# Hybrid layer: convolution, attention, linear attention, feed-forward and mLSTM branches

A Trainium2 kernel in raw Bass, and a series of changes to it. Each change is traced through the code, then its result is given.

Activations for 256 tokens of width 1024 stay in SBUF in `H`, while weight slabs stream from HBM through `raw` into high and low parts, `whi` and `wlo`, and `seg_f` forms each product as three matmuls accumulated in a PSUM bank. Each engine has a `Queue` with one semaphore; the tokens that its calls return are passed as `after` lists, and `wait` skips any value that the queue has already seen. Side work, such as the attention, convolution and gating branches, is written as Python generators that `side()` advances between matmul groups, drawing PSUM banks from the five-bank pool `MISC`. Scratch comes from the two `t512` buffers of `tmp()`, with `tuse` keeping the tokens of the last users of each. `Sum` squares pairs of `H` rows on Scalar and adds them on Vector; with `lag=True` each pair's addition is put off to the next `add`.

## The inputs

The reference program's inputs, by name, type and shape:

~~~text
x: float32 [1, 256, 1024]
p: float32 [1, 1, 256, 256]
norm1_g: float32 [1, 1024]
w_in: float32 [1, 1024, 5136]
sg_ln_g: float32 [1, 512]
sg_ln_b: float32 [1, 512]
sg_w: float32 [1, 4, 128, 128]
sg_b: float32 [1, 4, 128]
gla_w_a2: float32 [1, 16, 256]
gla_b_a: float32 [1, 256]
gla_norm_g: float32 [1, 512]
att_rel_bias: float32 [1, 8, 320]
conv_dw_w: float32 [1, 31, 512]
conv_dw_b: float32 [1, 512]
conv_ln_g: float32 [1, 512]
conv_ln_b: float32 [1, 512]
w_branch: float32 [1, 4, 512, 1024]
w_gate: float32 [1, 4, 1024, 1024]
b_gate: float32 [1, 4, 1024]
w_out: float32 [1, 1024, 1024]
norm2_g: float32 [1, 1024]
w_ff1: float32 [1, 1024, 4096]
w_ff2: float32 [1, 4096, 1024]
norm3_g: float32 [1, 1024]
w_ple_gate: float32 [1, 1024, 1024]
b_ple_gate: float32 [1, 1024]
w_ple: float32 [1, 256, 1024]
final_g: float32 [1024]
c_2: float32 [1, 1024]
positions_2: int32 [1, 256]
ada_w_2: float32 [1, 1024, 6144]
ada_b_2: float32 [1, 6144]
norm1_g_2: float32 [1, 1024]
norm2_g_2: float32 [1, 1024]
normf_g_2: float32 [1024]
w_in_2: float32 [1, 1024, 5640]
b_in_2: float32 [1, 5640]
conv_w_2: float32 [1, 4, 1024]
conv_b_2: float32 [1, 1024]
m_norm_g_2: float32 [1, 512]
p_mlstm_2: float32 [1, 512, 1024]
p_moba_2: float32 [1, 512, 1024]
w_out_2: float32 [1, 1024, 1024]
w_gate_2: float32 [1, 1024, 2816]
w_up_2: float32 [1, 1024, 2816]
w_down_2: float32 [1, 2816, 1024]
~~~

## The kernel

This version passes the check below. Parts that the changes do not touch are left out, as marked.

~~~python
from contextlib import ExitStack
import numpy as np
import concourse.bass as bass
from concourse import mybir
F32 = mybir.dt.float32
F32R = mybir.dt.float32r
I32 = mybir.dt.int32
ALU = mybir.AluOpType
ACT = mybir.ActivationFunctionType
AXX = mybir.AxisListType.X
D = 1024
T = 256
KD = 8
SLAB = 8
NRAW = 5
NHL = 4
POOLS = 80
TAPS = (3, 40, 5)
EPS = 1e-6
NEG = -1e30
FF2 = 2816
NF2 = FF2 // 128
TWO_PI = 6.283185307179586
# ... lines 24 to 62 left out
LIMIT = {("w_in", 2560): 2576, ("w_in_2", 2048): 2056}
def n_units():
    n = 0
    for kind, w, lead, c0, m, k in plan():
        n += m * k if kind == "F" else (m // 128) * k
    return n
def n_slabs():
    return -(-n_units() // SLAB)
# ... lines 71 to 79 left out
MATS = {"U": 0, "I": 128, "TRI": 256, "RT": 384, "IND": 512, "CM": 514}
NMAT = 514 + 384
def build(nc, A, out):
    ctx = ExitStack()
    COFF, NCOL = columns()
    PLAN = plan()
    NS = n_slabs()
    with ctx:
        def sem(name):
            return ctx.enter_context(nc.semaphore(name))
        def sb(name, shape, dt=F32, c=ctx):
            return c.enter_context(nc.sbuf_tensor(name, shape, dt))
        class Queue:
            def __init__(self, name, engine):
                self.name, self.e, self.sem, self.n, self.seen = name, engine, sem("s_" + name), 0, {}
            def wait(self, toks):
# ... lines 96 to 99 left out
                for key, (s, v) in need.items():
                    if self.seen.get(key, 0) < v:
                        self.seen[key] = v
                        self.e.wait_ge(s, v)
            def __call__(self, fn, after=(), inc=True):
                self.wait(after)
                i = fn(self.e)
# ... lines 107 to 111 left out
            @property
            def last(self):
                return (self.name, self.sem, self.n)
        PE, V, S = Queue("pe", nc.tensor), Queue("dve", nc.vector), Queue("act", nc.scalar)
        G, SP = Queue("pool", nc.gpsimd), Queue("sp", nc.sync)
        class Ring:
            def __init__(self, name, n):
                self.name, self.sems, self.k, self.n = name, [sem(f"{name}{i}") for i in range(n)], [0] * n, n
            def load(self, slot, dst, src, after=(), q=None):
                q = q or SP
                q.wait(after)
                s = self.sems[slot]
                q.e.dma_start(dst, src).then_inc(s, 16)
                self.k[slot] += 1
                return (f"{self.name}{slot}", s, 16 * self.k[slot])
        once = [0]
        def load(dst, src, after=(), q=None):
            once[0] += 1
            return Ring(f"ld{once[0]}_", 1).load(0, dst, src, after, q)
        def fence(toks, queues):
            for q in queues:
                q.wait(toks)
        raw = sb("raw", [128, NRAW, SLAB * 128])
        whi = sb("whi", [128, NHL, SLAB * 128], F32R)
        wlo = sb("wlo", [128, NHL, SLAB * 128], F32R)
        cols = sb("cols", [128, NCOL])
        mats = sb("mats", [128, NMAT])
        ones = sb("ones", [128, 128])
        cosT = sb("cosT", [128, T])
        sinT = sb("sinT", [128, T])
        H = sb("H", [128, KD, T])
        Ahi = sb("Ahi", [128, KD, T], F32R)
        Alo = sb("Alo", [128, KD, T], F32R)
        mod = sb("mod", [128, 48])
        modg = sb("modg", [128, 24])
        t512 = [sb(f"t512_{i}", [128, 512]) for i in range(2)]
        nrm = sb("nrm", [128, 5 * T])
        acc, std, rbc, rbc2 = nrm[:, 0:2 * T], nrm[:, 2 * T:3 * T], nrm[:, 3 * T:4 * T], nrm[:, 4 * T:5 * T]
        banks = [ctx.enter_context(nc.psum_tensor(f"bank{i}", [128, 512], F32)) for i in range(8)]
        class Pool:
            def __init__(self, bs):
                self.free = [(b, []) for b in bs]
            def get(self):
                assert self.free, "no bank is free"
                return self.free.pop(0)
            def put(self, b, toks):
                self.free.append((b, list(toks)))
        MAIN, MISC = Pool(banks[0:3]), Pool(banks[3:8])
        def col(name, i=0, p=slice(0, 128)):
            return cols[p, COFF[name] + i:COFF[name] + i + 1]
        def mat(name, n=128):
            return mats[:, MATS[name]:MATS[name] + n]
# ... lines 164 to 168 left out
        def stream_dma(upto):
            while state["dma"] < min(upto, NS):
                s = state["dma"]
                old = s - NRAW
                if s == 0:
                    for q in range(4):
                        c = slice(q * 256, q * 256 + 256)
                        arr[q, 0] = load(raw[:, 0, c], A["stream"][0][:, c])
                    state["dma"] = 1
                    continue
                arr[s] = rawring.load(s % NRAW, raw[:, s % NRAW, :], A["stream"][s],
                                      [hit[old], lot[old]] if old >= 0 else [])
                state["dma"] += 1
# ... lines 182 to 211 left out
        def stream_conv(upto):
            stream_hi(upto)
            stream_lo(upto)
        def unit(n=1):
# ... lines 216 to 220 left out
            assert o + n <= SLAB
            PE.wait([hit[s], lot[s]] if s else [hit[o // 2, 0], lot[o // 2, 0]])
            state["unit"] += n
            sl = slice(o * 128, (o + n) * 128)
            return whi[:, s % NHL, sl], wlo[:, s % NHL, sl], s, (o + n == SLAB)
        def mm(o, l, r, start, stop, inc=False, after=(), chk=False):
            return PE(lambda e: e.matmul(o, l, r, start=start, stop=stop, skip_group_check=chk), after, inc)
        HOP = "hop"
        side_tasks = []
        tick = [0]
        def aside(g, period=2):
            side_tasks.append((g, period))
        def side():
            tick[0] += 1
            stream_lo(state["conv"])
            stream_hi(state["unit"] // SLAB + NHL)
            due = [t for t in side_tasks if tick[0] % t[1] == 0]
            while due:
                for t in list(due):
                    r = next(t[0], "end")
                    if r == "end":
                        side_tasks.remove(t)
                    if r != HOP:
                        due.remove(t)
        def drain_side():
            while side_tasks:
                side()
        class X:
            def __init__(self, hi, lo, k):
                n = k // len(hi)
                self.hi = [hi[i // n][:, i % n, :] for i in range(k)]
                self.lo = [lo[i // n][:, i % n, :] for i in range(k)]
                self.k, self.tok = k, [[] for _ in range(k)]
        def seg_f(x, n, evac):
            kind, wn, lead, c0, m, K = PLAN[state["seg"]]
            state["seg"] += 1
            assert (kind, m, K) == ("F", n, x.k), (PLAN[state["seg"] - 1], n, x.k)
            for p in range(-(-n // 2)):
                b, free = MAIN.get()
                nt = min(2, n - 2 * p)
                for k in range(K):
                    for j in range(nt):
                        o = b[:, j * T:(j + 1) * T]
                        hi, lo, s, endslab = unit()
                        xh, xl = x.hi[k], x.lo[k]
                        mm(o, hi, xl, j == 0 and k == 0, False, after=list(x.tok[k]) + (free if k == 0 else []),
                           chk=True)
                        mm(o, lo, xh, False, False, chk=True)
                        last = k == K - 1
                        tk = mm(o, hi, xh, False, last and j == nt - 1, inc=endslab or last, chk=True)
                        if endslab:
                            slab_pe[s] = tk
                            if not (last and j == nt - 1):
                                side()
                MAIN.put(b, evac(p, b, nt, tk))
                side()
# ... lines 277 to 300 left out
        def split(src, hi, lo, after, heng=None, leng=None):
            heng, leng = heng or S, leng or V
            if heng is S:
                a = S(lambda e: e.activation(hi, src, ACT.Copy), after)
            else:
                a = heng(lambda e: e.tensor_copy(hi, src), after)
            b = leng(lambda e: e.tensor_tensor(lo, src, hi.bitcast(F32), ALU.subtract), list(after) + [a])
            return [a, b]
        h0 = [load(H[:, 0:2, :], A["xT"][:, 0:2, :])]
        g1_t = load(cols[:, 0:8], A["cols"][:, 0:8])
        stream_dma(1)
        h0 += [load(H[:, 2 * p:2 * p + 2, :], A["xT"][:, 2 * p:2 * p + 2, :]) for p in range(1, 4)]
        SP_c = load(cols[:, 8:NCOL], A["cols"][:, 8:NCOL])
        stream_dma(3)
        m_tok = load(mats[:, :], A["mats"])
        stream_dma(NRAW)
        ones_t = V(lambda e: e.memset(ones[:, :], 1.0))
        state["seg"] = 0
        tflip = [0]
        def tmp():
            tflip[0] ^= 1
            return t512[tflip[0]]
        tuse = {}
        class Sum:
            def __init__(self, a=acc, gain=None):
                self.n, self.t, self.a, self.gain, self.left = 0, None, a[:, 0:T], gain, None
            def add(self, p, tok, t=None, lag=False):
                t = tmp() if t is None else t
                old = [tok] + tuse.get(id(t), [])
                if self.gain is None:
                    q = [S(lambda e: e.activation(t[:, :], H[:, 2 * p:2 * p + 2, :], ACT.Square), old)]
                else:
                    q = [S(lambda e, j=j: e.activation(t[:, j * T:(j + 1) * T], H[:, 2 * p + j, :], ACT.Square,
                                                       scale=col(self.gain, 2 * p + j)), old) for j in range(2)]
                self.flush()
                self.left = (t, q)
                if not lag:
                    self.flush()
            def flush(self):
                if self.left is None:
                    return
                t, q = self.left
                self.left = None
                if self.n:
                    self.t = V(lambda e: e.tensor_tensor(self.a, self.a, t[:, 0:T], ALU.add), [q[0], self.t])
                    self.t = V(lambda e: e.tensor_tensor(self.a, self.a, t[:, T:2 * T], ALU.add), [q[-1], self.t])
                else:
                    self.t = V(lambda e: e.tensor_tensor(self.a, t[:, 0:T], t[:, T:2 * T], ALU.add), q + Sum.free)
                tuse[id(t)] = [self.t]
                self.n += 1
            free = []
            def total(self, bank, free):
                self.flush()
                Sum.free = [mm(bank[:, 0:T], ones[:, :], self.a, True, True, inc=True,
                               after=[self.t, ones_t] + free)]
                return Sum.free[0]
        def rsqrt_of(bank, tk, dst, scale):
            a = S(lambda e: e.activation(std[:, :], bank[:, 0:T], ACT.Sqrt, scale=scale, bias=col("eps")),
                  [tk, SP_c, state.get("std")])
            r = V(lambda e: e.reciprocal(dst[:, :], std[:, :]), [a])
            state["std"] = r
            return a, r
        def norm_rstd(sm, dst):
            b, free = MISC.get()
            tk = sm.total(b, free)
            a, r = rsqrt_of(b, tk, dst, 1.0 / D)
            MISC.put(b, [a])
            return r
        p1 = ExitStack()
        ph = {}
        def s1(name, shape, dt=F32):
            return sb(name, shape, dt, p1)
        TB = s1("TB", [128, 8, 384])
        bc1 = s1("bc1", [128, 1792])
# ... lines 375 to 390 left out
        ak = s1("ak", [128, 4, T])
        av = s1("av", [128, 2, 512])
        ypad = s1("ypad", [128, 4, 30 + T])
        cv = s1("cv", [128, 4, T])
        cg = s1("cg", [128, 4, T])
        St = s1("St", [128, 4, 2, 128])
        dec = s1("dec", [128, 2, 4])
        stat = s1("stat", [128, 16])
        scr = s1("scr", [128, 1024])
        pad_t = G(lambda e: e.memset(ypad[:, :, 0:30], 0.0))
        Hs = H
        sm = Sum()
        xA = X([Ahi], [Alo], 8)
        xH = X([Yhi[1], Yhi[2]], [Ylo[1], Ylo[2]], 8)
        def scaled_split(*a):
            for _ in split_steps(*a):
                pass
        def split_steps(x, rb, g, after, shift=None):
            hv = [t512[i][:, j * T:(j + 1) * T] for i in range(2) for j in range(2)]
            use = [tuse.get(id(t512[i]), []) for i in range(2) for j in range(2)]
            def rest(k, m):
                t, hi, lo = hv[k % 4], x.hi[k], x.lo[k]
                if shift is None:
                    x.tok[k] = split(t, hi, lo, [m])
                else:
                    a = S(lambda e: e.activation(hi, t, ACT.Identity, bias=shift(k)), [m])
                    x.tok[k] = [a, V(lambda e: e.scalar_tensor_tensor(
                        out=lo, in0=t, scalar=shift(k), in1=hi.bitcast(F32), op0=ALU.add, op1=ALU.subtract),
                        [m, a])]
                use[k % 4] = list(x.tok[k])
            prev = None
            for k in range(8):
                wait = list(after(k)) + use[k % 4]
                if rb is None:
                    m = V(lambda e: e.tensor_scalar(hv[k % 4], H[:, k, :], g(k), None, ALU.mult), wait)
                else:
                    m = V(lambda e: e.scalar_tensor_tensor(out=hv[k % 4], in0=H[:, k, :], scalar=g(k), in1=rb[:, :],
                                                           op0=ALU.mult, op1=ALU.mult), wait)
                if prev:
                    rest(*prev)
                prev = (k, m)
                for i in range(2):
                    tuse[id(t512[i])] = use[2 * i] + use[2 * i + 1] + [m]
                if k % 2:
                    yield
            rest(*prev)
            for i in range(2):
                tuse[id(t512[i])] = use[2 * i] + use[2 * i + 1]
# ... lines 439 to 450 left out
        def pairv(b):
            return b[:, :].rearrange("p (j t) -> p j t", j=2)
        def ev_cg(p, b, nt, tk):
            if p == 0:
                ph["r1"] = norm_rstd(sm, rbc)
            m = [V(lambda e, j=j: e.tensor_tensor(cg[:, 2 * p + j, :], b[:, j * T:(j + 1) * T], rbc[:, :], ALU.mult),
                   [tk, ph["r1"]]) for j in range(2)]
            g = cg[:, 2 * p:2 * p + 2, :]
            cgt[p] = S(lambda e: e.activation(g, g, ACT.Sigmoid), m)
            return m
        def ev_ca(p, b, nt, tk):
            m = [V(lambda e, j=j: e.tensor_tensor(cg[:, 2 * p + j, :], cg[:, 2 * p + j, :], rbc[:, :], ALU.mult),
                   [cgt[p]]) for j in range(2)]
            t = V(lambda e: e.tensor_tensor(ypad[:, 2 * p:2 * p + 2, 30:30 + T], pairv(b), cg[:, 2 * p:2 * p + 2, :],
                                            ALU.mult), [tk] + m)
            cat[p] = t
            return [t]
        def xa_task():
            yield from split_steps(xA, rbc, lambda k: col("n1g", k), lambda k: [ph["r1"]])
        seg_f(xH, 4, ev_cg)
        aside(xa_task(), 1)
        seg_f(xH, 4, ev_ca)
        Y0 = X([Yhi[0]], [Ylo[0]], 4)
        Y3 = X([Yhi[1]], [Ylo[1]], 4)
        Y1 = X([Yhi[2]], [Ylo[2]], 4)
        def stat_free():
            return []
        def conv_task():
            t = [None] * 4
            rate = lambda: TAPS[0] if state["unit"] // SLAB < TAPS[1] else TAPS[2]
            taps = rate()
            for j in range(31):
                for ct in range(4):
                    y = ypad[:, ct, j:j + T]
                    w = col("cw", ct * 31 + j)
                    o = cv[:, ct, :]
                    if j == 0:
                        t[ct] = V(lambda e, y=y, w=w, o=o, ct=ct: e.tensor_scalar(
                            o, y, w, col("cb", ct), ALU.mult, ALU.add), [cat[ct // 2], pad_t, SP_c])
                    else:
                        t[ct] = V(lambda e, y=y, w=w, o=o: e.scalar_tensor_tensor(
# ... lines 492 to 511 left out
            for ct in range(4):
                tk = mm(b[:, 0:T], ones[:, :], ypad[:, ct, 0:T], ct == 0, ct == 3, inc=ct == 3, after=[q] + free)
            rs = cg[:, 1, :]
            sd = cg[:, 2, :]
            a = S(lambda e: e.activation(sd, b[:, 0:T], ACT.Sqrt, scale=1.0 / 512, bias=col("eps")),
                  [tk, cat[0], cat[1]])
            MISC.put(b, [a])
            r = V(lambda e: e.reciprocal(rs, sd), [a])
            for ct in range(4):
                m = V(lambda e, ct=ct: e.tensor_tensor(cv[:, ct, :], cv[:, ct, :], rs, ALU.mult), [r, q])
                z = S(lambda e, ct=ct: e.activation(ypad[:, ct, 0:T], cv[:, ct, :], ACT.Silu, bias=col("clb", ct),
                                                    scale=col("clg", ct)), [m, tk])
                Y3.tok[ct] = split(ypad[:, ct, 0:T], Y3.hi[ct], Y3.lo[ct], [z])
                yield
        while not all(xA.tok):
            side()
        bc_t = load(bc1[:, :], A["bc1"])
        sgw_t = load(sgw[:, :, :], A["sgw"])
        wa_t = load(wa2[:, :], A["wa2"])
        aside(conv_task(), 1)
        vtt = {}
        def gelu(dst, b, tk):
            return S(lambda e: e.activation(dst, b, ACT.Gelu_apprx_tanh), [tk])
        def ev_v(tt, b, tk):
            t = gelu(vt[:, tt, :], b[:, :], tk)
            vtt[tt] = t
            return [t]
        seg_t(xA, 512, ev_v)
        def sg_task():
            v = [vt[:, tt, :] for tt in range(2)]
            q = []
            for tt in range(2):
# ... lines 544 to 547 left out
                a = V(lambda e: e.tensor_scalar(v[tt], v[tt], stat[:, tt:tt + 1], None, ALU.subtract), [a])
                q.append(S(lambda e: e.activation(scr[:, 512 * tt:512 * tt + 512], v[tt], ACT.Square,
                                                  accum_out=stat[:, 2 + tt:3 + tt]), [a]))
            yield
            a = S(lambda e: e.activation(stat[:, 4:6], stat[:, 2:4], ACT.Sqrt, scale=1.0 / 512, bias=col("eps")), q)
            yield
            r = V(lambda e: e.reciprocal(stat[:, 6:8], stat[:, 4:6]), [a])
            for tt in range(2):
                a = V(lambda e: e.scalar_tensor_tensor(
                    out=v[tt], in0=v[tt], scalar=stat[:, 6 + tt:7 + tt], in1=bc1[:, 256:768], op0=ALU.mult,
                    op1=ALU.mult), [r, q[tt], bc_t])
                vtt[tt] = V(lambda e: e.tensor_tensor(v[tt], v[tt], bc1[:, 768:1280], ALU.add), [a])
                yield
            while "u" not in ph:
                yield
            yield
            for gp in range(2):
                b, free = MISC.get()
                for j in range(2):
                    g = 2 * gp + j
                    for n in range(2):
                        tk = mm(b[:, j * 256 + n * 128:j * 256 + n * 128 + 128], vt[:, n, g * 128:(g + 1) * 128],
                                sgw[:, g, :], True, True, inc=(j, n) == (1, 1), after=[vtt[n], sgm_t] + free)
                o = scr[:, gp * 512:(gp + 1) * 512]
                a = []
                for n in range(2):
                    bv = b[:, :].rearrange("p (g n i) -> p g n i", g=2, n=2)[:, :, n, :]
                    ov = o.rearrange("p (g n i) -> p g n i", g=2, n=2)[:, :, n, :]
                    sv = bc1[:, 1280 + gp * 256:1280 + gp * 256 + 256].rearrange("p (g i) -> p g i", g=2)
                    a.append(V(lambda e, bv=bv, ov=ov, sv=sv: e.tensor_tensor(ov, bv, sv, ALU.add), [tk]))
                MISC.put(b, a)
                m = V(lambda e, o=o, gp=gp: e.tensor_tensor(o, o, u_t[:, 2 * gp:2 * gp + 2, :].rearrange(
                    "p g t -> p (g t)"), ALU.mult), a + [ph["u"][gp]])
                t = split(o, Yhi[0][:, 2 * gp:2 * gp + 2, :].rearrange("p g t -> p (g t)"),
                          Ylo[0][:, 2 * gp:2 * gp + 2, :].rearrange("p g t -> p (g t)"), [m])
                Y0.tok[2 * gp] = Y0.tok[2 * gp + 1] = t
                yield
        aside(sg_task(), 1)
        ul = []
        def ev_u(p, b, nt, tk):
            t = gelu(u_t[:, 2 * p:2 * p + 2, :], b[:, :], tk)
            ul.append(t)
            return [t]
        sgm_t = G(lambda e: e.memset(sgw[64:128, :, 0:64], 0.0), [sgw_t, G.last])
        fence([G.last], [G])
        seg_f(xA, 4, ev_u)
        ph["u"] = ul
        def ev_a(p, b, nt, tk):
            ph["a"] = V(lambda e: e.tensor_copy(aT[:, :], b[:, 0:T]), [tk])
            return [ph["a"]]
        seg_f(xA, 1, ev_a)
        gkt, gvt = {}, {}
        def ev_gk(tt, b, tk):
            gkt[tt] = S(lambda e: e.activation(gk[:, tt, :], b[:, 0:256], ACT.Copy), [tk])
            return [gkt[tt]]
        def ev_gv(tt, b, tk):
            gvt[tt] = S(lambda e: e.activation(gv[:, tt, :], b[:, :], ACT.Copy), [tk])
            return [gvt[tt]]
        def gla_task():
            b, free = MISC.get()
            for tt in range(2):
                tk = mm(b[:, tt * 256:(tt + 1) * 256], aT[0:16, tt * 128:(tt + 1) * 128], wa2[:, :], True, True,
                        inc=tt == 1, after=[ph["a"], wa_t] + free)
            z = [V(lambda e, tt=tt: e.tensor_tensor(la[:, tt, :], b[:, tt * 256:(tt + 1) * 256], bc1[:, 0:256],
                                                    ALU.add), [tk, bc_t]) for tt in range(2)]
            MISC.put(b, z)
            a = S(lambda e: e.activation(lb[:, :, :], la[:, :, :], ACT.Abs), z)
            yield
            a = S(lambda e: e.activation(lb[:, :, :], lb[:, :, :], ACT.Exp, scale=-1.0), [a])
            yield
            a = S(lambda e: e.activation(lb[:, :, :], lb[:, :, :], ACT.Ln, bias=1.0), [a])
            yield
            m = V(lambda e: e.tensor_scalar(la[:, :, :], la[:, :, :], 0.0, None, ALU.min), [a])
            m = V(lambda e: e.tensor_tensor(la[:, :, :], la[:, :, :], lb[:, :, :], ALU.subtract), [m])
            yield
            b, free = MISC.get()
            b2, free2 = MISC.get()
            for tt in range(2):
                tk = mm(b[:, tt * 256:(tt + 1) * 256], mat("U"), la[:, tt, :], True, True, inc=tt == 1,
                        after=[m, m_tok] + free)
            for pr in range(2):
                for tt in range(2):
                    tk2 = mm(b2[:, 4 * pr + 2 * tt:4 * pr + 2 * tt + 2], la[:, tt, pr * 128:(pr + 1) * 128],
                             mat("IND", 2), True, True, inc=(pr, tt) == (1, 1), after=free2)
            x = S(lambda e: e.activation(lb[:, :, :], b[:, :], ACT.Exp, scale=1.0 / 16), [tk, m])
            d = S(lambda e: e.activation(dec[:, :, :], b2[:, 0:8], ACT.Exp, scale=1.0 / 16), [tk2])
            MISC.put(b, [x])
            MISC.put(b2, [d])
            yield
            while 1 not in gvt:
                yield
            kd = V(lambda e: e.tensor_tensor(lb[:, :, :], lb[:, :, :], gk[:, :, :], ALU.mult),
# ... lines 640 to 642 left out
            for c in range(4):
# ... lines 644 to 664 left out
                if c % 2:
                    yield
            while "gr" not in ph or not all(Y0.tok):
                yield
            osc = [t for k in range(4) for t in Y0.tok[k]]
            for hf in range(2):
                hs = slice(64 * hf, 64 * hf + 64)
                b, free = MISC.get()
                for pr in range(2):
                    for c in range(4):
                        tk = mm(b[:, pr * 256 + c * 64:pr * 256 + c * 64 + 64], St[hs, c, pr, :],
                                gq[hs, pr, c * 64:(c + 1) * 64], True, True, inc=(pr, c) == (1, 3),
                                after=sprev + [ph["gq"]] + free)
                sq = scr[:, 0:512]
                o = scr[:, 512:1024]
                q = S(lambda e: e.activation(sq, b[:, :], ACT.Square), [tk] + osc)
                yield
                b2, free2 = MISC.get()
                tk2 = mm(b2[:, :], ones[:, :], sq, True, True, inc=True, after=[q] + free2)
                a = S(lambda e: e.activation(sq, b2[:, :], ACT.Sqrt, scale=1.0 / 128, bias=col("eps")), [tk2])
                MISC.put(b2, [a])
                r = V(lambda e: e.reciprocal(sq, sq), [a])
                m = V(lambda e: e.tensor_tensor(o, b[:, :], sq, ALU.mult), [r] + osc)
                osc = [m]
                MISC.put(b, [m])
                for pr in range(2):
                    h = 2 * pr + hf
                    w = V(lambda e, pr=pr, h=h: e.scalar_tensor_tensor(
                        out=gr[:, h, :], in0=o[:, pr * 256:(pr + 1) * 256], scalar=col("glag", h), in1=gr[:, h, :],
                        op0=ALU.mult, op1=ALU.mult), [m] + ph["gr"])
                    Y1.tok[h] = split(gr[:, h, :], Y1.hi[h], Y1.lo[h], [w])
                yield
        seg_t(xA, 256, ev_gk)
        aside(gla_task(), 1)
        seg_t(xA, 512, ev_gv)
        def ev_gq(p, b, nt, tk):
            ph["gq"] = S(lambda e: e.activation(gq[:, :, :], b[:, :], ACT.Copy, scale=0.125), [tk])
            return [ph["gq"]]
        grl = []
        def ev_gr(p, b, nt, tk):
            t = S(lambda e: e.activation(gr[:, 2 * p:2 * p + 2, :], b[:, :], ACT.Silu), [tk])
            grl.append(t)
            return [t]
        tb_t = load(TB[:, :, :], A["TB"])
        seg_f(xA, 2, ev_gq)
        seg_f(xA, 4, ev_gr)
        ph["gr"] = grl
        aqt, akt, avt = {}, {}, {}
        def ev_aq(p, b, nt, tk):
            aqt[p] = S(lambda e: e.activation(aq[:, 2 * p:2 * p + 2, :], b[:, :], ACT.Copy, scale=0.125), [tk])
            return [aqt[p]]
        def ev_ak(p, b, nt, tk):
            akt[p] = S(lambda e: e.activation(ak[:, 2 * p:2 * p + 2, :], b[:, :], ACT.Copy), [tk])
            return [akt[p]]
        def ev_av(tt, b, tk):
            avt[tt] = S(lambda e: e.activation(av[:, tt, :], b[:, :], ACT.Copy), [tk])
            return [avt[tt]]
# ... lines 722 to 724 left out
        def att_task(q, k, v, qkt, vtok, bias, btok, Y, pbuf, st, bcol=None):
            ptt = {}
            sfree = [[], []]
            HF = range(2)
            TT = ((0, 0, 128), (1, 128, 384))
            for hp in range(4):
# ... lines 731 to 760 left out
                for hf in HF:
                    sp, pt = pbuf[hf]
                    b, free = MISC.get()
                    for j in range(3):
                        tk = PE(lambda e: e.transpose(b[:, j * 128:(j + 1) * 128], sp[:, j * 128:(j + 1) * 128],
                                                      ident), w[hf] + [m_tok] + free if j == 0 else (), inc=j == 2)
                    cp.append(S(lambda e: e.activation(pt, b[:, 0:384], ACT.Copy),
                                [tk] + ([ptt[hf]] if hf in ptt else [])))
                    sfree[hf] = [tk]
                    MISC.put(b, [cp[hf]])
                yield
                ob, ofree = MISC.get()
                for hf in HF:
                    h, pt = 2 * hp + hf, pbuf[hf][1]
                    o = ob[64 * hf:64 * hf + 64, 0:T]
                    mm(o, v[:, 0, h * 64:(h + 1) * 64], pt[:, 0:256], True, False,
                       after=[cp[hf], vtok[0], vtok[1]] + ofree, chk=True)
                    tk = mm(o[:, 128:256], v[:, 1, h * 64:(h + 1) * 64], pt[:, 256:384], False, True, inc=True,
                            chk=True)
                    ptt[hf] = tk
                if bcol is None:
                    a = S(lambda e, ob=ob, hp=hp: e.activation(Y.hi[hp], ob[:, 0:T], ACT.Copy), [tk])
                    l = V(lambda e, ob=ob, hp=hp: e.tensor_tensor(Y.lo[hp], ob[:, 0:T],
                                                                  Y.hi[hp].bitcast(F32), ALU.subtract), [tk, a])
                    MISC.put(ob, [l])
                    Y.tok[hp] = [a, l]
                else:
                    t = tmp()
                    a = S(lambda e, ob=ob, hp=hp, t=t: e.activation(t[:, 0:T], ob[:, 0:T], ACT.Identity,
                                                                    bias=bcol(hp)), [tk] + tuse.get(id(t), []))
# ... lines 791 to 794 left out
        xM = X([Yhi[1], Yhi[2]], [Ylo[1], Ylo[2]], 8)
        def gate_branch(n, bi, Y, last):
            def ev_g(p, b, nt, tk):
                ts = [S(lambda e, j=j: e.activation(gates[:, 2 * p + j, :], b[:, j * T:(j + 1) * T], ACT.Identity,
                                                    bias=col("bgate", 8 * n + 2 * p + j)),
                        [tk] + gfree.get(p, [])) for j in range(2)]
                gtok[p] = ts
                return ts
            def ev_p(p, b, nt, tk):
# ... lines 804 to 814 left out
                if bi == 3:
                    q = slice(2 * (p % 2), 2 * (p % 2) + 2)
                    xM.tok[2 * p] = xM.tok[2 * p + 1] = split(mg, Yhi[1 + p // 2][:, q, :],
                                                              Ylo[1 + p // 2][:, q, :], [m, ph["g_done"]])
                return [t]
            seg_f(xA, 8, ev_g)
            ph["g_done"] = PE.last
            last()
            for p in range(0, 4, 2):
                gtok[p] = gtok[p + 1] = [S(lambda e: e.activation(
                    gates[:, 2 * p:2 * p + 4, :], gates[:, 2 * p:2 * p + 4, :], ACT.Sigmoid), gtok[p] + gtok[p + 1])]
            seg_f(Y, 8, ev_p)
            return PE.last
        tbm_t = [G(lambda e: e.memset(TB[0:64, :, 64:128], NEG), [tb_t, G.last])]
        tbm_t.append(G(lambda e: e.memset(TB[0:64, :, 320:384], NEG), tbm_t))
        fence([G.last], [G])
        P1 = s1("P1", [128, 2, 384])
        stat2 = s1("stat2", [128, 16])
        Y2 = X([Yhi[0]], [Ylo[0]], 4)
        def wait_y(Y):
            def f():
                while not all(Y.tok):
                    side()
            return f
        att = {}
        def start_att():
            wait_y(Y0)()
        gate_branch(0, 0, Y0, wait_y(Y0))
        p0_done = PE.last
        def att_start():
            fence([p0_done], [S, V])
            aside(att_task(aq, ak, av, lambda hp: [aqt[hp // 2], akt[hp // 2]], [avt[0], avt[1]],
                                       lambda h: TB[:, h, :], tbm_t, Y2,
                                       [(P1[:, 0, :], nrm[:, T:T + 384]), (P1[:, 1, :], nrm[:, T + 384:T + 768])], stat2), 1)
# ... lines 849 to 854 left out
        xa_done = ph["g_done"]
        def resid(sm, g=None, gain=None):
            def ev(p, b, nt, tk):
                h = H[:, 2 * p:2 * p + 2, :]
# ... lines 859 to 873 left out
        def gain_pair(p, name, done):
            t = tmp()
            m = [V(lambda e: e.tensor_scalar(t[:, j * T:(j + 1) * T], H[:, 2 * p + j, :], col(name, 2 * p + j), None,
                                             ALU.mult), [ht[p]] + tuse.get(id(t), [])) for j in range(2)]
            tuse[id(t)] = xA.tok[2 * p] = xA.tok[2 * p + 1] = split(
                t[:, :].rearrange("p (j t) -> p j t", j=2), Ahi[:, 2 * p:2 * p + 2, :], Alo[:, 2 * p:2 * p + 2, :],
                m + [done])
# ... lines 881 to 931 left out
            def fetch(n):
                if n < 48:
                    d[n] = aring.load(n % 3, araw[:, n % 3, :],
                                      A["ada"][n // 6, :, (n % 6) * 1024:(n % 6) * 1024 + 1024], [use[n % 3]])
# ... lines 936 to 988 left out
        def ev_ff1(p, b, nt, tk):
            if p == 0:
                r = norm_rstd(sm, rbc)
                ph["r2"] = V(lambda e: e.tensor_tensor(rbc2[:, :], rbc[:, :], rbc[:, :], ALU.mult), [r])
                for i in range(2):
                    pass
            return ev_ff(p, b, nt, tk)
# ... lines 996 to 1013 left out
        tb = split(pT[:, :, :], Bhi[:, :, :], Blo[:, :, :], [pt_t])
        xB.tok = [tb, tb]
        seg_f(xF, 8, ev_ff2)
        plt = {}
        def ev_ple(p, b, nt, tk):
            plt[p] = S(lambda e: e.activation(ple[:, 2 * p:2 * p + 2, :], b[:, :], ACT.Copy),
                       [tk, ph["trigTrue"]] + tb)
            return [plt[p]]
        seg_f(xB, 8, ev_ple)
        ph["r3"] = norm_rstd(sm, rbc)
        sm_a = Sum()
        puse = {}
        sqa = [araw[:, i, 512:1024] for i in range(2)]
        acc_b = ftmp
        smB = Sum(a=acc_b, gain="fg")
        def ev_pg(p, b, nt, tk):
            t = araw[:, p % 3, 0:512]
            ts = [V(lambda e, j=j: e.tensor_tensor(t[:, j * T:(j + 1) * T], b[:, j * T:(j + 1) * T], rbc[:, :],
                                                   ALU.mult), [tk, ph["r3"]] + puse.get(p - 3, []))
                  for j in range(2)]
            ss = [S(lambda e, j=j: e.activation(t[:, j * T:(j + 1) * T], t[:, j * T:(j + 1) * T], ACT.Sigmoid,
                                                bias=col("bple", 2 * p + j)), ts) for j in range(2)]
            m = V(lambda e: e.tensor_tensor(ple[:, 2 * p:2 * p + 2, :], ple[:, 2 * p:2 * p + 2, :],
                                            t.rearrange("p (j t) -> p j t", j=2), ALU.mult), ss + [plt[p]])
            puse[p] = [m]
            h = V(lambda e: e.tensor_tensor(H[:, 2 * p:2 * p + 2, :], H[:, 2 * p:2 * p + 2, :],
                                            ple[:, 2 * p:2 * p + 2, :], ALU.add), [m, ht[p]])
            ht[p] = h
            sm_a.add(p, h, sqa[p % 2], lag=True)
            smB.add(p, h, lag=True)
            return ts
        while "mod" not in ph:
            side()
        fence([ph["mod"]], [S])
        Sum.free = [PE.last]
        seg_f(xA, 8, ev_pg)
        pg_done = PE.last
        drain_side()
        sm_a.flush()
        smB.flush()
        b2, free2 = MISC.get()
        cc = V(lambda e: e.scalar_tensor_tensor(out=smB.a, in0=sm_a.a, scalar=EPS, in1=smB.a, op0=ALU.mult,
                                                op1=ALU.add), [sm_a.t, smB.t])
        tk2 = mm(b2[:, 0:T], ones[:, :], smB.a, True, True, inc=True, after=[cc] + free2)
        b, free = MISC.get()
        tk = sm_a.total(b, free)
        a2 = S(lambda e: e.activation(std[:, :], b2[:, 0:T], ACT.Sqrt, scale=1.0 / D, bias=col("eps2")),
               [tk2, state["std"]])
        MISC.put(b2, [a2])
        r2 = V(lambda e: e.reciprocal(rbc2[:, :], std[:, :]), [a2])
        state["std"] = r2
        gg = V(lambda e: e.tensor_tensor(modg[:, 16:24], modg[:, 0:8], cols[:, COFF["fg"]:COFF["fg"] + 8],
                                         ALU.mult), [ph["mod"]])
        scaled_split(xA, rbc2, lambda k: modg[:, 16 + k:17 + k], lambda k: [r2, gg, ht[k // 2], pg_done],
                     lambda k: mod[:, k:k + 1])
        a, r = rsqrt_of(b, tk, rbc, 1.0 / D)
        MISC.put(b, [a])
        for k in range(8):
            ht[k // 2] = V(lambda e: e.scalar_tensor_tensor(out=H[:, k, :], in0=H[:, k, :], scalar=col("fg", k),
                                                            in1=rbc[:, :], op0=ALU.mult, op1=ALU.mult), [r])
        ff_done = [PE.last, V.last, S.last, G.last]
        p2.close()
        p3 = ExitStack()
        def s3(name, shape, dt=F32):
            return sb(name, shape, dt, p3)
# ... lines 1079 to 1107 left out
        def ev_if(p, b, nt, tk):
            ph["if"] = S(lambda e: e.activation(ifg[:, :], b[:, 0:T], ACT.Identity, bias=col("bmi")), [tk])
            return [ph["if"]]
# ... lines 1111 to 1137 left out
        def ev_mqk(p, b, nt, tk):
            ts = [S(lambda e, j=j: e.activation(mpad[:, 2 * p + j, 3:3 + T], b[:, j * T:(j + 1) * T], ACT.Identity,
                                                bias=col("bmqk", 2 * p + j)), [tk]) for j in range(2)]
            mpt[p] = ts
            return ts
# ... lines 1143 to 1160 left out
        def ev_mv(tt, b, tk):
            mvt[tt] = V(lambda e: e.tensor_tensor(mv[:, tt, :], b[:, :], bc2[:, :], ALU.add), [tk, bc2_t])
            return [mvt[tt]]
        def ev_av2(tt, b, tk):
            avt2[tt] = S(lambda e: e.activation(av2[:, tt, :], b[:, :], ACT.Copy), [tk])
            return [avt2[tt]]
# ... lines 1167 to 1169 left out
        def mlstm_task():
            while "rcol" not in ph:
                yield
            HF = range(2)
            TT = ((0, 0, 128), (1, 128, 384))
# ... lines 1175 to 1278 left out
        def ev_aqk(p, b, nt, tk):
            ts = [S(lambda e, j=j: e.activation(a8[:, 2 * p + j, :], b[:, j * T:(j + 1) * T], ACT.Identity,
                                                bias=col("baqk", 2 * p + j)), [tk]) for j in range(2)]
            rot[p] = ts
            return ts
# ... lines 1284 to 1319 left out
        def ev_mo(p, b, nt, tk):
            ts = [S(lambda e, j=j: e.activation(mo[:, 2 * p + j, :], b[:, j * T:(j + 1) * T], ACT.Identity,
                                                bias=col("bmo", 2 * p + j)), [tk]) for j in range(2)]
            mol.extend(ts)
            return ts
# ... lines 1325 to 1327 left out
        def ev_gab(p, b, nt, tk):
            ts = [S(lambda e, j=j: e.activation(gab[:, 2 * p + j, :], b[:, j * T:(j + 1) * T], ACT.Identity,
                                                bias=col("bgab", 2 * p + j)), [tk]) for j in range(2)]
            gt2[p] = ts
            return ts
# ... lines 1333 to 1340 left out
        def ev_pa(p, b, nt, tk):
            m2[p] = V(lambda e: e.tensor_tensor(mg2[:, 2 * p:2 * p + 2, :], pairv(b), gab[:, 8 + 2 * p:10 + 2 * p, :],
                                                ALU.mult), [tk] + gt2[4 + p])
            return [m2[p]]
# ... lines 1345 to 1374 left out
            def ev_zg(p, b, nt, tk, i=i):
                sgt[i] = S(lambda e: e.activation(sg_[:, i, :], b[:, :], ACT.Silu), [tk] + sgfree[i])
                return [sgt[i]]
            def ev_zu(p, b, nt, tk, i=i, j=j):
                m = V(lambda e: e.tensor_tensor(sg_[:, i, :], b[:, :], sg_[:, i, :], ALU.mult), [tk, sgt[i]])
                t = split(sg_[:, i, :], Uhi[:, 2 * j:2 * j + 2, :].rearrange("p a t -> p (a t)"),
                          Ulo[:, 2 * j:2 * j + 2, :].rearrange("p a t -> p (a t)"), [m])
                xU.tok[2 * j] = xU.tok[2 * j + 1] = t
                sgfree[i] = t
                return [m]
# ... lines 1385 to 1399 left out
def _cols_of(v):
    v = np.asarray(v).reshape(-1)
    return v.reshape(-1, 128).T
def _arrays(x):
# ... lines 1404 to 1426 left out
    def put(name, v):
        c[:, off[name]:off[name] + v.shape[1]] = v
# ... lines 1429 to 1458 left out
    c[:, off["freq"]] = np.tile(inv, 4)
# ... lines 1460 to 1497 left out
def kernel(**inputs):
# ... lines 1499 to 1502 left out
    A = {n: nc.dram_tensor("in_" + n, a.shape, mybir.dt.from_np(a.dtype), kind="ExternalInput").ap()
         for n, a in arrays.items()}
    o = nc.dram_tensor("out_0", (128, KD, T), F32, kind="ExternalOutput").ap()
# ... lines 1506 to 1510 left out
~~~

## The check

Each version is built for the chip and then run in the instruction-level simulator with its race detector on. The run must end, and the outputs must be finite and agree with the reference within bounds. A version can fail by a data race (a PSUM bank conflict among them), a semaphore race, a deadlock, NaN or inf, wrong values, a read of memory that it has not written, or a refusal by the build. The simulator fills memory that was never written with NaN and refuses most reads of bytes that still belong to an earlier tile.

## Change 1, to the kernel above

~~~diff
--- before.py
+++ after.py
@@ -825,9 +825,8 @@
                     gates[:, 2 * p:2 * p + 4, :], gates[:, 2 * p:2 * p + 4, :], ACT.Sigmoid), gtok[p] + gtok[p + 1])]
             seg_f(Y, 8, ev_p)
             return PE.last
-        tbm_t = [G(lambda e: e.memset(TB[0:64, :, 64:128], NEG), [tb_t, G.last])]
+        tbm_t = [G(lambda e: e.memset(TB[0:64, :, 64:128], NEG), [tb_t, sgm_t])]
         tbm_t.append(G(lambda e: e.memset(TB[0:64, :, 320:384], NEG), tbm_t))
-        fence([G.last], [G])
         P1 = s1("P1", [128, 2, 384])
         stat2 = s1("stat2", [128, 16])
         Y2 = X([Yhi[0]], [Ylo[0]], 4)
~~~

The first memset on `TB` now waits for `sgm_t` in place of `G.last`, and the `fence` that made the Pool queue wait for its own last instruction after the two memsets is removed. Two things are to be checked: whether every reader or later writer of `TB` waits for both tokens in `tbm_t`, and whether `sgm_t` and `tb_t` cover everything the first memset must follow.

The second memset takes the list `tbm_t` holding the first token, and its own token is then appended, so the list still carries both. `att_task` receives that list beside `TB[:, h, :]`, exactly as in the kernel above. The removed `fence` acted on `G` alone; `seen` belongs to one queue, so no reader on another engine drew an order from it.

`TB` is filled by the load behind `tb_t`, which the first memset still awaits; no other printed line touches `TB` before that memset, and none writes it after the second. The token `sgm_t` stands for the memset on `sgw[64:128, :, 0:64]`, another buffer, and the kept `fence` directly after that memset has already made Pool wait for it. The GPSIMD page of the Trainium skill says the eight cores do not wait for one another between Pool instructions, but each finishes its own share first. Both `TB[0:64, ...]` memsets start at partition 0, so cores 0 to 3 write rows 16k to 16k+15. An instruction over a full 128-row tile, such as `ypad[:, :, 0:30]`, gives those rows to the same cores. The memsets' columns, 64 to 127 and 320 to 383, are disjoint.

Verdict: it passes the check.

Result: the version passed the check.

## Change 2, to the kernel above

This one passes the check and is taken as given; a later change starts from it.

~~~diff
--- before.py
+++ after.py
@@ -137,6 +137,7 @@
         cols = sb("cols", [128, NCOL])
         mats = sb("mats", [128, NMAT])
         ones = sb("ones", [128, 128])
+        epsm = sb("epsm", [128, 128])
         cosT = sb("cosT", [128, T])
         sinT = sb("sinT", [128, T])
         H = sb("H", [128, KD, T])
@@ -315,6 +316,7 @@
         m_tok = load(mats[:, :], A["mats"])
         stream_dma(NRAW)
         ones_t = V(lambda e: e.memset(ones[:, :], 1.0))
+        eps_t = V(lambda e: e.memset(epsm[:, :], EPS))
         state["seg"] = 0
         tflip = [0]
         def tmp():
@@ -620,6 +622,7 @@
             m = V(lambda e: e.tensor_scalar(la[:, :, :], la[:, :, :], 0.0, None, ALU.min), [a])
             m = V(lambda e: e.tensor_tensor(la[:, :, :], la[:, :, :], lb[:, :, :], ALU.subtract), [m])
             yield
+            yield
             b, free = MISC.get()
             b2, free2 = MISC.get()
             for tt in range(2):
@@ -678,6 +681,7 @@
                 sq = scr[:, 0:512]
                 o = scr[:, 512:1024]
                 q = S(lambda e: e.activation(sq, b[:, :], ACT.Square), [tk] + osc)
+                yield
                 yield
                 b2, free2 = MISC.get()
                 tk2 = mm(b2[:, :], ones[:, :], sq, True, True, inc=True, after=[q] + free2)
@@ -768,6 +772,7 @@
                                 [tk] + ([ptt[hf]] if hf in ptt else [])))
                     sfree[hf] = [tk]
                     MISC.put(b, [cp[hf]])
+                yield
                 yield
                 ob, ofree = MISC.get()
                 for hf in HF:
~~~

## Change 3, on top of change 2

This one passes the check and is taken as given; a later change starts from it.

~~~diff
--- before.py
+++ after.py
@@ -316,7 +316,6 @@
         m_tok = load(mats[:, :], A["mats"])
         stream_dma(NRAW)
         ones_t = V(lambda e: e.memset(ones[:, :], 1.0))
-        eps_t = V(lambda e: e.memset(epsm[:, :], EPS))
         state["seg"] = 0
         tflip = [0]
         def tmp():
@@ -773,7 +772,6 @@
                     sfree[hf] = [tk]
                     MISC.put(b, [cp[hf]])
                 yield
-                yield
                 ob, ofree = MISC.get()
                 for hf in HF:
                     h, pt = 2 * hp + hf, pbuf[hf][1]
~~~

## Change 4, on top of change 3

~~~diff
--- before.py
+++ after.py
@@ -137,7 +137,6 @@
         cols = sb("cols", [128, NCOL])
         mats = sb("mats", [128, NMAT])
         ones = sb("ones", [128, 128])
-        epsm = sb("epsm", [128, 128])
         cosT = sb("cosT", [128, T])
         sinT = sb("sinT", [128, T])
         H = sb("H", [128, KD, T])
@@ -1030,15 +1029,15 @@
         acc_b = ftmp
         smB = Sum(a=acc_b, gain="fg")
         def ev_pg(p, b, nt, tk):
-            t = araw[:, p % 3, 0:512]
+            t = tmp()
             ts = [V(lambda e, j=j: e.tensor_tensor(t[:, j * T:(j + 1) * T], b[:, j * T:(j + 1) * T], rbc[:, :],
-                                                   ALU.mult), [tk, ph["r3"]] + puse.get(p - 3, []))
+                                                   ALU.mult), [tk, ph["r3"]] + tuse.get(id(t), []))
                   for j in range(2)]
             ss = [S(lambda e, j=j: e.activation(t[:, j * T:(j + 1) * T], t[:, j * T:(j + 1) * T], ACT.Sigmoid,
                                                 bias=col("bple", 2 * p + j)), ts) for j in range(2)]
             m = V(lambda e: e.tensor_tensor(ple[:, 2 * p:2 * p + 2, :], ple[:, 2 * p:2 * p + 2, :],
-                                            t.rearrange("p (j t) -> p j t", j=2), ALU.mult), ss + [plt[p]])
-            puse[p] = [m]
+                                            t[:, :].rearrange("p (j t) -> p j t", j=2), ALU.mult), ss + [plt[p]])
+            tuse[id(t)] = [m]
             h = V(lambda e: e.tensor_tensor(H[:, 2 * p:2 * p + 2, :], H[:, 2 * p:2 * p + 2, :],
                                             ple[:, 2 * p:2 * p + 2, :], ALU.add), [m, ht[p]])
             ht[p] = h
~~~

The `epsm` allocation is removed, and `ev_pg` takes its scratch from `tmp()` with `tuse` in place of `araw` with `puse`. Two things are to be checked: whether the `t512` buffer pending in `smB.left` is summed by `flush` before a later `add` squares into it, and whether `tuse` names the last reader of `t` when `ev_pg` writes it again.

`tmp()` alternates between two buffers. `ev_pg` now calls it for `t`, and `smB.add(p, h, lag=True)` calls it once more, so each `p` makes two flips. Name the buffers A and B: at p = 0 `t` is A and the squares go to B; at p = 1 `t` is A and the squares go to B again.

At p = 0 the lagged add stores `self.left = (t, q)` with B unsummed. At p = 1 `add` issues both `ACT.Square` calls into B before `self.flush()`. Their `old` is `h` plus `tuse` for B, and `flush` sets that entry only after issuing the sum. On Vector, the sum that `sm_a` flushes follows `h`, and then comes the sum of B's halves into `ftmp`. That sum waits for the squares of p = 0 and `Sum.free`, and the squares of p = 1 do not wait for it. Scalar may overwrite B while Vector reads it: a data race on that `t512` buffer.

For A, `m` reads `t` after both sigmoids in `ss`, and `tuse[id(t)] = [m]` is awaited by the next `ts`, so the second place holds.

Verdict: it fails with a data race.

Result: the version failed with a data race.

~~~text
RaceCondition: Single-core race (core 0)
WRITE(t512_0) without proper synchronization with prior op READ(t512_0) which is DVE instruction #606, but this WRITE is only synchronized with DVE instructions through #604.
Prior Instruction I-7566 : DVE TensorTensor out=[dt.float32@ftmp_set:[[512, 128], [1, 256]]] in=[dt.float32@t512_0_set:[[512, 128], [1, 256]], dt.float32@t512_0_set+256:[[512, 128], [1, 256]]] op=AluOpType.add  update:S[s_dve]++1
Current Instruction I-7564 : ACT Activation out=[dt.float32@t512_0_set:[[512, 128], [1, 256]]] in=[dt.float32@H_set+512:[[2048, 128], [1, 256]], 0, dt.float32@cols_set+26:[[380, 128], [1, 1]], 0] func=ActivationFunctionType.Square  update:S[s_act]++1
~~~

## Change 5, to the kernel above

~~~diff
--- before.py
+++ after.py
@@ -1027,15 +1027,15 @@
         acc_b = ftmp
         smB = Sum(a=acc_b, gain="fg")
         def ev_pg(p, b, nt, tk):
-            t = araw[:, p % 3, 0:512]
+            t = tmp()
             ts = [V(lambda e, j=j: e.tensor_tensor(t[:, j * T:(j + 1) * T], b[:, j * T:(j + 1) * T], rbc[:, :],
-                                                   ALU.mult), [tk, ph["r3"]] + puse.get(p - 3, []))
+                                                   ALU.mult), [tk, ph["r3"]] + tuse.get(id(t), []))
                   for j in range(2)]
             ss = [S(lambda e, j=j: e.activation(t[:, j * T:(j + 1) * T], t[:, j * T:(j + 1) * T], ACT.Sigmoid,
                                                 bias=col("bple", 2 * p + j)), ts) for j in range(2)]
             m = V(lambda e: e.tensor_tensor(ple[:, 2 * p:2 * p + 2, :], ple[:, 2 * p:2 * p + 2, :],
-                                            t.rearrange("p (j t) -> p j t", j=2), ALU.mult), ss + [plt[p]])
-            puse[p] = [m]
+                                            t[:, :].rearrange("p (j t) -> p j t", j=2), ALU.mult), ss + [plt[p]])
+            tuse[id(t)] = [m]
             h = V(lambda e: e.tensor_tensor(H[:, 2 * p:2 * p + 2, :], H[:, 2 * p:2 * p + 2, :],
                                             ple[:, 2 * p:2 * p + 2, :], ALU.add), [m, ht[p]])
             ht[p] = h
~~~

The scratch of `ev_pg` moves from three rotating rows of `araw` to the two `t512` buffers handed out by `tmp()`, with `tuse` replacing `puse`. Two things are to be checked: whether the tokens in `tuse` cover all earlier use of `t` when `ev_pg` writes it, and whether `smB.add` with `lag=True` never squares into the buffer its unflushed `left` still holds.

When `ev_pg` writes `t`, its two `ts` multiplies wait for `tuse.get(id(t), [])`. The sigmoids `ss` follow `ts`, `m` follows `ss` and is the last reader, and `tuse[id(t)] = [m]` hands it to the next `p`. Earlier users such as `gain_pair` and `split_steps` leave their tokens in the same dictionary, so this place holds.

`smB.add` also calls `tmp()`, making two calls for each `p` over two buffers. The squares therefore land in one fixed buffer at every `p`, with `t` in the other. At p = 0 `smB.left` keeps that buffer, with its sum not yet issued. At p = 1 `add` reads `old`, issues two squares into the same buffer, and only then calls `self.flush()`, whose `tensor_tensor` adds its halves into `ftmp`.

The squares wait for `h`, two Vector instructions ahead of that addition, and for an older `tuse` entry. The Trainium skill's architecture page says engines run in parallel and meet only through semaphores. No semaphore puts the Vector read before Scalar's new write, so the squares of p = 0 can be lost: a data race.

Verdict: it fails with a data race.

Result: the version failed with a data race.

~~~text
RaceCondition: Single-core race (core 0)
WRITE(t512_0) without proper synchronization with prior op READ(t512_0) which is DVE instruction #606, but this WRITE is only synchronized with DVE instructions through #604.
Prior Instruction I-7564 : DVE TensorTensor out=[dt.float32@ftmp_set:[[512, 128], [1, 256]]] in=[dt.float32@t512_0_set:[[512, 128], [1, 256]], dt.float32@t512_0_set+256:[[512, 128], [1, 256]]] op=AluOpType.add  update:S[s_dve]++1
Current Instruction I-7562 : ACT Activation out=[dt.float32@t512_0_set:[[512, 128], [1, 256]]] in=[dt.float32@H_set+512:[[2048, 128], [1, 256]], 0, dt.float32@cols_set+26:[[380, 128], [1, 1]], 0] func=ActivationFunctionType.Square  update:S[s_act]++1
~~~
